# A change to a kernel

A Trainium2 kernel in Tile for eight cores. Each change is traced through the code before it is run; then its result is given, and at the end why.

## The inputs

From the reference program:

~~~python
D_MODEL = 1024
BATCH = 1
SEQ = 1024
DEPTH = 1
N_SB_HEADS = 8
SB_HEAD_DIM = 64
SB_WIDTH = N_SB_HEADS * SB_HEAD_DIM
POOL_WINDOWS = (2, 4, 8, 16)
N_POOL_GROUPS = len(POOL_WINDOWS)
POOL_GROUP_DIM = 128
POOL_WIDTH = N_POOL_GROUPS * POOL_GROUP_DIM
MIX_WIDTH = SB_WIDTH + POOL_WIDTH
IN_PROJ_WIDTH = 3 * SB_WIDTH + POOL_WIDTH
Q_BLOCK = 128
N_EXPERT_GROUPS = 4
EXPERTS_PER_GROUP = 4
N_EXPERTS = N_EXPERT_GROUPS * EXPERTS_PER_GROUP
TOP_K_IN_GROUP = 2
EXPERT_HIDDEN = 512
DEEPNORM_ALPHA = (2.0 * DEPTH) ** 0.25
DEEPNORM_BETA = (8.0 * DEPTH) ** -0.25
LN_EPS = 1e-5
N_MOD = 6
kernel_name = "hybrid_stickbreak_pool_hmoe_deepnorm_adaln"
_drawn_inputs = setup_float32
def setup_float32(seed: int = 0) -> dict:
    key = jax.random.key(0)
    ks = jax.random.split(key, 20)
    f32 = jnp.float32
    n = lambda k, shape, s: jax.random.normal(k, shape, f32) * s
    d = D_MODEL
    w_in = n(ks[4], (DEPTH, d, IN_PROJ_WIDTH), d ** -0.5)
    v_cols = jnp.zeros((IN_PROJ_WIDTH,), f32).at[2 * SB_WIDTH:3 * SB_WIDTH].set(1.0)
    w_in = w_in * (1.0 + (DEEPNORM_BETA - 1.0) * v_cols)
    return {
        "x": n(ks[0], (BATCH, SEQ, d), 1.0),
        "c": n(ks[1], (BATCH, d), 1.0),
        "w_ada": n(ks[2], (DEPTH, d, N_MOD * d), 0.1 * d ** -0.5),
        "b_ada": n(ks[3], (DEPTH, N_MOD * d), 0.01),
        "w_in": w_in,
        "w_pool": n(ks[5], (DEPTH, N_POOL_GROUPS, POOL_GROUP_DIM, POOL_GROUP_DIM), POOL_GROUP_DIM ** -0.5),
        "pool_scale": 1.0 + n(ks[6], (DEPTH, POOL_WIDTH), 0.05),
        "w_out": n(ks[7], (DEPTH, MIX_WIDTH, d), DEEPNORM_BETA * MIX_WIDTH ** -0.5),
        "ln1_g": 1.0 + n(ks[8], (DEPTH, d), 0.02),
        "ln1_b": n(ks[9], (DEPTH, d), 0.02),
        "w_router_group": n(ks[10], (DEPTH, d, N_EXPERT_GROUPS), d ** -0.5),
        "b_router_group": n(ks[11], (DEPTH, N_EXPERT_GROUPS), 0.01),
        "w_router_expert": n(ks[12], (DEPTH, d, N_EXPERTS), d ** -0.5),
        "b_router_expert": n(ks[13], (DEPTH, N_EXPERTS), 0.01),
        "w_gate": n(ks[14], (DEPTH, N_EXPERTS, d, EXPERT_HIDDEN), d ** -0.5),
        "w_up": n(ks[15], (DEPTH, N_EXPERTS, d, EXPERT_HIDDEN), DEEPNORM_BETA * d ** -0.5),
        "w_down": n(ks[16], (DEPTH, N_EXPERTS, EXPERT_HIDDEN, d), DEEPNORM_BETA * EXPERT_HIDDEN ** -0.5),
        "ln2_g": 1.0 + n(ks[17], (DEPTH, d), 0.02),
        "ln2_b": n(ks[18], (DEPTH, d), 0.02),
    }
def setup_float32(seed=0):
    import zlib
    import numpy as np
    out = dict(_drawn_inputs(seed))
    spreads = {}
    factors = {'b_ada': 6.167,
     'pool_scale': 3.402,
     'ln1_g': 24.574,
     'ln1_b': 23.372,
     'b_router_group': 200.0,
     'b_router_expert': 200.0,
     'ln2_g': 23.757,
     'ln2_b': 23.998,
     'w_router_expert': 19.226,
     'w_router_group': 6.523,
     'w_gate': 5.814,
     'w_up': 5.431,
     'w_down': 5.434}
    for name, (base, spread) in spreads.items():
        noise = np.random.default_rng([zlib.crc32(name.encode()), seed]).standard_normal(out[name].shape)
        drawn = base * np.exp(spread * noise) if base else spread * noise
        out[name] = __import__('jax').numpy.asarray(drawn.astype(out[name].dtype))
    for name, factor in factors.items():
        out[name] = (out[name] * factor).astype(out[name].dtype)
    return out
def setup_inputs():
    return {k: jnp.asarray(v).astype(jnp.bfloat16) for k, v in setup_float32(0).items()}
~~~

## The kernel

This version passes the check below.

~~~python
import numpy as np
import concourse.bass as bass
from concourse import mybir
F32 = mybir.dt.float32
F16 = mybir.dt.float16
BF = mybir.dt.bfloat16
U32 = mybir.dt.uint32
ACT = mybir.ActivationFunctionType
OP = mybir.AluOpType
AX = mybir.AxisListType
ALPHA = 2.0 ** 0.25
EPS = 1e-5
GROUPS = [list(range(8))]
CAP = 40
def input_shard_spec():
    ax = ("core_a", "core_b", "hbm")
    return {
        "x": (None, ax, None),
        "c": (None, ax),
        "w_ada": (None, ax, None),
    }
def _pool_consts():
    b = np.zeros((4, 128, 3, 128), np.float32)
    for g, w in enumerate((2, 4, 8, 16)):
        for t in range(128):
            for s in range(128):
                if 0 <= t - s < w:
                    b[g, s, 0, t] = 1.0 / w
                    b[g, s, 2, t] = 1.0 / min(t + 1, w)
                if 0 <= t + 128 - s < w:
                    b[g, s, 1, t] = 1.0 / w
            b[g, t, 0, t] -= 1.0
            b[g, t, 2, t] -= 1.0
    return b.astype(np.float16)
def kernel(tc, ins, outs):
    from contextlib import ExitStack
    nc = tc.nc
    V, S, T, G, SY = nc.vector, nc.scalar, nc.tensor, nc.gpsimd, nc.sync
    pid = nc.partition_id()
    idx = np.arange(128)
    poolc = nc.inline_tensor(_pool_consts(), name="poolc")
    tri_np = np.zeros((128, 5, 128), np.float16)
    tri_np[:, 0, :] = -1.0 * (idx[:, None] >= idx[None, :])
    tri_np[:, 1, :] = -1.0
    tri_np[:, 2, :] = np.eye(128)
    tri_np[:, 3, :] = (idx[:, None] <= idx[None, :])
    tri_np[:, 4, :] = -30000.0 * (idx[:, None] >= idx[None, :])
    tric = nc.inline_tensor(tri_np, name="tric")
    eyec = nc.inline_tensor(np.eye(128, dtype=np.float32), name="eyec")
    iotac = nc.inline_tensor(np.tile(np.arange(1, CAP + 1, dtype=np.float16)[None, :], (128, 16)), name="iotac")
    misc_np = np.zeros((128, 16), np.float32)
    misc_np[:, 0:16] = np.arange(16)[None, :]
    miscc = nc.inline_tensor(misc_np, name="miscc")
    with ExitStack() as ctx:
        ep = ctx.enter_context
        cst = ep(tc.tile_pool(name="cst", bufs=1))
        wk = ep(tc.tile_pool(name="wk", bufs=2))
        wka = ep(tc.tile_pool(name="wka", bufs=4))
        big = ep(tc.tile_pool(name="big", bufs=1))
        psA = ep(tc.tile_pool(name="psA", bufs=6, space=bass.MemoryType.PSUM))
        psO = ep(tc.tile_pool(name="psO", bufs=2, space=bass.MemoryType.PSUM))
        def pst(name, shape=(128, 512), dt=F32):
            return psA.tile(list(shape), dt, name=name, tag="a")
        xo = big.tile([128, 1024], BF, name="xo")
        SY.dma_start(out=xo[:], in_=ins["x"][0])
        tri = cst.tile([128, 5, 128], F16, name="tri")
        S.dma_start(out=tri[:], in_=tric[:, :, :])
        cT = cst.tile([128, 1], BF, name="cT")
        S.dma_start(out=cT[:], in_=ins["c"].rearrange("a p -> p a"))
        wada = big.tile([128, 6144], BF, name="wada", tag="sp")
        SY.dma_start(out=wada[:, 0:2048], in_=ins["w_ada"][0, :, 0:2048])
        bad = cst.tile([48, 128], BF, name="bad")
        S.dma_start(out=bad[:], in_=ins["b_ada"].rearrange("a (t p) -> (a t) p", p=128))
        win = big.tile([128, 8, 4, 64], BF, name="win", tag="win")
        wsrc = ins["w_in"][0].rearrange("(k p) (s c) -> p k s c", p=128, c=512)
        for s in range(4):
            SY.dma_start(out=win[:, :, s, :], in_=wsrc[:, :, s, bass.ds(pid * 64, 64)])
        ident16 = tri[:, 2, :]
        idb = cst.tile([128, 128], BF, name="idb")
        G.tensor_copy(idb[:], ident16)
        half = cst.tile([128, 8], F32, name="half")
        G.memset(half[:], -0.5)
        warm = cst.tile([128, 8], F32, name="warm")
        G.memset(warm[:], 1.0)
        G.tensor_tensor(warm[:, 0:1], warm[:, 0:1], half[:, 0:1], OP.pow)
        def stats(srcs, nm, eps):
            s6 = cst.tile([128, len(srcs), 6], F32, name=nm + "s")
            mvx = cst.tile([128, 2], F32, name=nm + "m")
            rr = cst.tile([128, 1], F32, name=nm + "r")
            for h, a in enumerate(srcs):
                V.bn_stats(s6[:, h, :], a)
            V.bn_aggr(mvx[:], s6[:])
            V.tensor_scalar(rr[:], mvx[:, 1:2], eps, None, OP.add)
            G.tensor_tensor(rr[:], rr[:], half[:, 0:1], OP.pow)
            return mvx[:, 0:1], rr[:, 0:1]
        mu0, rr0 = stats([xo[:, 0:512], xo[:, 512:1024]], "l0", EPS)
        xn = big.tile([128, 1024], F16, name="xn", tag="xn")
        xT = big.tile([128, 8, 128], F16, name="xT", tag="xT")
        xg = [big.tile([128, 8, 4, 128], F16, name="xg%d" % h, tag="xg%d" % h) for h in range(2)]
        for h in range(2):
            V.tensor_scalar(xn[:, h * 512:(h + 1) * 512], xo[:, h * 512:(h + 1) * 512], mu0, rr0, OP.subtract, OP.mult)
            pt = pst("pt", (128, 4, 128), F16)
            for i in range(4):
                k = h * 4 + i
                T.transpose(pt[:, i, :], xn[:, k * 128:(k + 1) * 128], ident16)
            (S.copy if h else V.tensor_copy)(xT[:, h * 4:(h + 1) * 4], pt[:])
        cs = cst.tile([128, 1], F16, name="cs")
        S.activation(cs[:], cT[:], ACT.Silu)
        pbd = pst("pbd", (128, 48), BF)
        T.transpose(pbd[:], bad[:], idb[0:48, 0:48])
        bsc = cst.tile([128, 48], F32, name="bsc")
        V.tensor_scalar(bsc[:], pbd[:], 0.125, None, OP.mult)
        mym = cst.tile([128, 48], F32, name="mym")
        modA = cst.tile([128, 8, 16], F32, name="modA")
        modB = cst.tile([128, 8, 32], F32, name="modB")
        mp = cst.tile([128, 48], F32, name="mp")
        def matvec(t0, t1):
            pm = pst("pm")
            for t in range(t0, t1):
                T.matmul(pm[:, t:t + 1], wada[:, t * 128:(t + 1) * 128], cs[:, 0:1], start=True, stop=True)
            V.tensor_tensor(mym[:, t0:t1], pm[:, t0:t1], bsc[:, t0:t1], OP.add)
        wbot = big.tile([128, 4, 1024], BF, name="wbot")
        wtop = big.tile([128, 4, 1024], BF, name="wtop", tag="wt")
        wpl = cst.tile([64, 8, 128], BF, name="wpl")
        psc = cst.tile([128, 4], BF, name="psc")
        psc32 = cst.tile([128, 4], F32, name="psc32")
        lnr = big.tile([128, 4, 1024], BF, name="lnr")
        bm = cst.tile([128, 3, 128], F16, name="bm")
        with tc.collective(replica_groups=GROUPS, shared_outs=[xg[0][:], xg[1][:], modA[:]], sems=3) as cc:
            rA, r0, r1 = cc.sems
            matvec(0, 16)
            iA = cc.remote_dma_broadcast_einops(modA[:], mym[:, 0:16], remote_sem=rA, repeat="R p f -> S p R f")
            i0 = cc.remote_dma_broadcast_einops(xg[0][:].rearrange("p r k t -> p r (k t)"), xT[:, 0:4].rearrange("p k t -> p (k t)"), remote_sem=r0, repeat="R p f -> S p R f")
            i1 = cc.remote_dma_broadcast_einops(xg[1][:].rearrange("p r k t -> p r (k t)"), xT[:, 4:8].rearrange("p k t -> p (k t)"), remote_sem=r1, repeat="R p f -> S p R f")
            cc.wait_inc(rA, iA, acquire=[modA[:]])
            for t in (wada[0:1, 2048:2049], wbot[0:1, 0, 0:1], wtop[:, 0, 0:1], lnr[:, 0, 0:1], wpl[0:1, 0, 0:1], bm[0:1, 0, 0:1]):
                G.tensor_copy(t, modA[0:t.shape[0], 0, 0:1])
            SY.dma_start(out=wada[:, 2048:], in_=ins["w_ada"][0, :, 2048:])
            SY.dma_start(out=bm[:], in_=poolc[bass.ds(pid // 2, 1), :, :, :].rearrange("o p a b -> p (o a) b"))
            SY.dma_start(out=wpl[:], in_=ins["w_pool"][0].rearrange("g (h c) e -> c (g h) e", c=64))
            SY.dma_start(out=psc[:], in_=ins["pool_scale"].rearrange("a (g e) -> e (a g)", e=128))
            SY.dma_start(out=wbot[:], in_=ins["w_out"][0, 512:1024, :].rearrange("(g p) n -> p g n", p=128))
            for r in range(8):
                SY.dma_start(out=wtop[16 * r:16 * r + 16], in_=ins["w_out"][0, 64 * r:64 * r + 64, :].rearrange("(h q) n -> q h n", q=16))
            V.tensor_reduce(mp[:, 0:16], modA[:].rearrange("p r t -> p t r"), AX.X, OP.add)
            cc.wait_inc(r0, i0, acquire=[xg[0][:]])
            cc.wait_inc(r1, i1, acquire=[xg[1][:]])
        V.tensor_scalar(mp[:, 8:16], mp[:, 8:16], 1.0, None, OP.add)
        sh16 = cst.tile([128, 8], F16, name="sh16")
        V.tensor_copy(sh16[:], mp[:, 0:8])
        sc1 = mp[:, 8:16]
        ws = big.tile([128, 8, 256], F16, name="ws", tag="ws")
        for k in range(8):
            if k % 3 < 2:
                V.tensor_scalar(ws[:, k], win[:, k].rearrange("p s c -> p (s c)"), sc1[:, k:k + 1], None, OP.mult)
            else:
                S.activation(ws[:, k], win[:, k].rearrange("p s c -> p (s c)"), ACT.Copy, scale=sc1[:, k:k + 1])
        pb = pst("pb")
        for j in range(2):
            for k in range(8):
                T.matmul(pb[:, j:j + 1], win[:, k, 2 * j:2 * j + 2, :].rearrange("p s c -> p (s c)"), sh16[:, k:k + 1], start=(k == 0), stop=(k == 7))
        bqk = cst.tile([128, 2], F32, name="bqk")
        V.tensor_copy(bqk[:], pb[:, 0:2])
        S.activation(warm[:, 1:2], warm[:, 0:1], ACT.Softplus)
        def keep_warm(n, lhsT, rhs):
            pwm = pst("pwm")
            for i in range(n):
                T.matmul(pwm[:], lhsT, rhs, start=True, stop=True)
        keep_warm(10, ws[:, 0, 0:128], xn[:, 0:512])
        qT = big.tile([128, 1024], F16, name="qT")
        G.memset(qT[64:128], 0.0)
        kT = big.tile([128, 1024], F16, name="kT")
        G.memset(kT[64:128], 0.0)
        pq = [pst("pq%d" % h) for h in range(2)]
        for kh in range(2):
            for h in range(2):
                for i in range(4):
                    k = kh * 4 + i
                    T.matmul(pq[h][:], ws[:, k, 0:128], xg[kh][:, 4 * h:4 * h + 4, i, :], start=(k == 0), stop=(k == 7))
        for h in range(2):
            V.tensor_scalar(qT[0:64, h * 512:(h + 1) * 512], pq[h][0:64], bqk[0:64, 0:1], 0.125, OP.add, OP.mult)
            S.activation(kT[0:64, h * 512:(h + 1) * 512], pq[h][64:128], ACT.Identity, bias=bqk[64:128, 0:1])
        vp = big.tile([128, 8, 128], F16, name="vp")
        vpT = big.tile([128, 1024], F16, name="vpT")
        def proj_vp(h):
            pv = pst("pv")
            for k in range(8):
                T.matmul(pv[:], ws[:, k, 128:256], xg[k // 4][:, 4 * h:4 * h + 4, k % 4, :], start=(k == 0), stop=(k == 7))
            V.tensor_scalar(vpT[:, h * 512:(h + 1) * 512], pv[:], bqk[:, 1:2], None, OP.add)
        def turn_vp(h):
            pt = pst("ptv", (128, 4, 128), F16)
            for i in range(4):
                T.transpose(pt[:, i, :], vpT[:, h * 512 + i * 128:h * 512 + (i + 1) * 128], ident16)
            V.tensor_copy(vp[:, h * 4:(h + 1) * 4, :], pt[:])
        spt = big.tile([128, 4608], F16, name="spt", tag="sp")
        sst = big.tile([128, 3584], F16, name="sst", tag="ss")
        offs, n0 = {}, 0
        for h in range(2):
            for kb in range(4 * h + 4):
                offs[kb, h] = n0 - max(kb * 128, h * 512)
                n0 += (h + 1) * 512 - max(kb * 128, h * 512)
        offs2, n0 = {}, 0
        for h in range(2):
            for kb in range(4 * h + 3):
                a = max((kb + 1) * 128, h * 512)
                offs2[kb, h] = n0 - a
                n0 += (h + 1) * 512 - a
        def sp(kb, h, a, e):
            o = offs[kb, h]
            return spt[:, o + a:o + e]
        def ss(kb, h, a, e):
            o = offs2[kb, h]
            return sst[:, o + a:o + e]
        def rng(kb, h):
            lo = kb * 128
            return lo, max(lo, h * 512), (h + 1) * 512
        def logits(pz, kb, h, last):
            lo, a, e = rng(kb, h)
            o = h * 512
            dg = lo >= h * 512
            T.matmul(pz[:, a - o:], kT[:, lo:lo + 128], qT[:, a:e], start=True, stop=(last and not dg))
            if dg:
                T.matmul(pz[:, a - o:a - o + 128], ident16, tri[:, 4, :], start=False, stop=last)
        def soft(h, kbs):
            for kb in kbs:
                lo, a, e = rng(kb, h)
                pz = pst("pz")
                logits(pz, kb, h, True)
                S.activation(sp(kb, h, a, e), pz[:, a - h * 512:], ACT.Softplus)
                if kb > 0:
                    if lo >= h * 512:
                        V.tensor_copy(ss(kb - 1, h, a, a + 128), sp(kb, h, a, a + 128))
                        if a + 128 < e:
                            V.tensor_tensor(ss(kb - 1, h, a + 128, e), ss(kb, h, a + 128, e), sp(kb, h, a + 128, e), OP.add)
                    else:
                        V.tensor_tensor(ss(kb - 1, h, a, e), ss(kb, h, a, e), sp(kb, h, a, e), OP.add)
        po = [psO.tile([128, 512], F32, name="po%d" % h, tag="o") for h in range(2)]
        def weights(h, kb):
            o = h * 512
            lo, a, e = rng(kb, h)
            pz = pst("pz2")
            logits(pz, kb, h, False)
            a2 = a + 128 if lo >= o else a
            T.matmul(pz[:, a - o:], tri[:, 0, :], sp(kb, h, a, e), start=False, stop=(a2 >= e))
            if a2 < e:
                T.matmul(pz[:, a2 - o:], tri[:, 1, :], ss(kb, h, a2, e), start=False, stop=True)
            at = wka.tile([128, 512], F16, name="at")
            S.activation(at[:, a - o:], pz[:, a - o:], ACT.Exp)
            return h, kb, at
        def values(h, kb, at):
            o = h * 512
            lo, a, e = rng(kb, h)
            T.matmul(po[h][:, a - o:], vp[:, kb, :], at[:, a - o:], start=(kb == 0), stop=(kb == 4 * h + 3))
        snd = big.tile([64, 8, 128], F16, name="snd", tag="xT")
        sndp = big.tile([64, 8, 128], F16, name="sndp")
        def pool(h):
            pp = pst("pp")
            for i in range(4):
                b = h * 4 + i
                o = pp[0:64, i * 128:(i + 1) * 128]
                if b == 0:
                    T.matmul(o, vp[:, 0, 64:128], bm[:, 2, :], start=True, stop=True)
                else:
                    T.matmul(o, vp[:, b, 64:128], bm[:, 0, :], start=True, stop=False)
                    T.matmul(o, vp[:, b - 1, 64:128], bm[:, 1, :], start=False, stop=True)
            V.tensor_copy(sndp[:, h * 4:(h + 1) * 4].rearrange("p s t -> p (s t)"), pp[0:64])
        wr = cst.tile([128, 8, 20], BF, name="wr")
        br = cst.tile([128, 20], BF, name="br")
        iot = cst.tile([128, 16, CAP], F16, name="iot")
        msc = cst.tile([128, 16], F32, name="msc")
        eye32 = cst.tile([128, 128], F32, name="eye32")
        wg = big.tile([128, 2, 8, 512], BF, name="wg", tag="wg")
        wu = big.tile([128, 2, 8, 512], BF, name="wu")
        wd = big.tile([128, 2, 4, 1024], BF, name="wd")
        SY.dma_start(out=wr[:, :, 0:4], in_=ins["w_router_group"][0].rearrange("(k p) n -> p k n", p=128))
        SY.dma_start(out=wr[:, :, 4:20], in_=ins["w_router_expert"][0].rearrange("(k p) n -> p k n", p=128))
        SY.dma_start(out=br[:, 0:4], in_=ins["b_router_group"][0:1, :].to_broadcast([128, 4]))
        SY.dma_start(out=br[:, 4:20], in_=ins["b_router_expert"][0:1, :].to_broadcast([128, 16]))
        SY.dma_start(out=iot[:].rearrange("p a b -> p (a b)"), in_=iotac[:, :])
        SY.dma_start(out=msc[:], in_=miscc[:, :])
        SY.dma_start(out=eye32[:], in_=eyec[:, :])
        for t in (wg[0:1, 0, 0, 0:1], wu[0:1, 0, 0, 0:1], wd[0:1, 0, 0, 0:1]):
            G.tensor_copy(t, modA[0:1, 0, 0:1])
        for j, n in enumerate(("ln1_g", "ln1_b", "ln2_g", "ln2_b")):
            SY.dma_start(out=lnr[:, j, :], in_=ins[n][0:1, :].to_broadcast([128, 1024]))
        def load_expert(x):
            SY.dma_start(out=wg[:, x], in_=ins["w_gate"][0, bass.ds(pid + 8 * x, 1)].rearrange("o (k p) n -> p (o k) n", p=128))
            SY.dma_start(out=wu[:, x], in_=ins["w_up"][0, bass.ds(pid + 8 * x, 1)].rearrange("o (k p) n -> p (o k) n", p=128))
            SY.dma_start(out=wd[:, x], in_=ins["w_down"][0, bass.ds(pid + 8 * x, 1)].rearrange("o (k p) n -> p (o k) n", p=128))
        load_expert(0)
        G.tensor_copy(psc32[:], psc[:])
        soft(0, (3, 2, 1, 0))
        with tc.collective(replica_groups=GROUPS, shared_outs=[modB[:]], sems=1) as cc:
            (rB,) = cc.sems
            matvec(16, 48)
            iB = cc.remote_dma_broadcast_einops(modB[:], mym[:, 16:48], remote_sem=rB, repeat="R p f -> S p R f")
            cc.wait_inc(rB, iB, acquire=[modB[:]])
        proj_vp(0)
        soft(1, (7, 6, 5, 4))
        turn_vp(0)
        proj_vp(1)
        soft(1, (3, 2))
        turn_vp(1)
        soft(1, (1, 0))
        V.tensor_reduce(mp[:, 16:48], modB[:].rearrange("p r t -> p t r"), AX.X, OP.add)
        V.tensor_scalar(mp[:, 16:24], mp[:, 16:24], 1.0, None, OP.add)
        V.tensor_scalar(mp[:, 32:48], mp[:, 32:48], 1.0, None, OP.add)
        gt1, sh2, sc2, gt2 = [mp[:, 8 * s:8 * s + 8] for s in (2, 3, 4, 5)]
        grow = big.tile([128, 2, 1024], F16, name="grow")
        g16 = cst.tile([128, 16], F16, name="g16")
        V.tensor_scalar(g16[:, 0:8], gt1, 1.0 / ALPHA, None, OP.mult)
        V.tensor_scalar(g16[:, 8:16], gt2, 1.0 / ALPHA, None, OP.mult)
        def build_grow(j):
            for h in range(2):
                pg = pst("pg")
                for i in range(4):
                    k = j * 8 + h * 4 + i
                    T.matmul(pg[:, i * 128:(i + 1) * 128], g16[:, k:k + 1].to_broadcast([128, 128]), ident16, start=True, stop=True)
                V.tensor_copy(grow[:, j, h * 512:(h + 1) * 512], pg[:])
        wbg = big.tile([128, 4, 1024], F16, name="wbg", tag="wbg")
        wtg = big.tile([128, 4, 1024], F16, name="wtg")
        wr32 = cst.tile([128, 8, 20], F32, name="wr32")
        wrm = cst.tile([128, 8, 24], F32, name="wrm")
        brr = cst.tile([128, 24], F32, name="brr")
        csum = cst.tile([128, 24], F32, name="csum")
        ones = cst.tile([128, 1], F32, name="ones")
        G.memset(wrm[:], 0.0)
        G.memset(brr[:], -3.0e38)
        G.memset(ones[:], 1.0)
        def build_router():
            V.tensor_copy(wr32[:], wr[:])
            V.tensor_tensor(wrm[:, :, 0:4], wr32[:, :, 0:4], sc2.unsqueeze(2).to_broadcast([128, 8, 4]), OP.mult)
            V.tensor_tensor(wrm[:, :, 8:24], wr32[:, :, 4:20], sc2.unsqueeze(2).to_broadcast([128, 8, 16]), OP.mult)
            pbr = pst("pbr", (128, 64))
            for k in range(8):
                T.matmul(pbr[:, 0:20], sh2[:, k:k + 1].to_broadcast([128, 128]), wr32[:, k, :], start=(k == 0), stop=(k == 7))
            for k in range(8):
                T.matmul(pbr[:, 32:56], ones[:].to_broadcast([128, 128]), wrm[:, k, :], start=(k == 0), stop=(k == 7))
            V.tensor_tensor(brr[:, 0:4], pbr[:, 0:4], br[:, 0:4], OP.add)
            V.tensor_tensor(brr[:, 8:24], pbr[:, 4:20], br[:, 4:20], OP.add)
            V.tensor_copy(csum[:], pbr[:, 32:56])
        todo = [(h, kb) for h in range(2) for kb in range(4 * h + 4)]
        queue = []
        for n, (h, kb) in enumerate(todo):
            queue.append(weights(h, kb))
            if n == 1:
                pool(0)
                pool(1)
            if n == 3:
                rcvp = big.tile([64, 8, 128], F16, name="rcvp")
                with tc.collective(replica_groups=GROUPS, shared_outs=[rcvp[:]], sems=1) as cc:
                    (recv,) = cc.sems
                    inc = cc.remote_dma_broadcast_einops(rcvp[:], sndp[:], remote_sem=recv, rearrange="R p S f -> S p R f")
                    cc.wait_inc(recv, inc, acquire=[rcvp[:]])
            if n == 4:
                build_grow(0)
                V.tensor_tensor(wbg[:], wbot[:], grow[:, 0:1, :].to_broadcast([128, 4, 1024]), OP.mult)
            if len(queue) > 2:
                values(*queue.pop(0))
                if n == 5:
                    V.tensor_copy(snd[:, 0:4].rearrange("p s t -> p (s t)"), po[0][0:64])
        while queue:
            values(*queue.pop(0))
        V.tensor_tensor(wtg[:], wtop[:], grow[:, 0:1, :].to_broadcast([128, 4, 1024]), OP.mult)
        V.tensor_copy(snd[:, 4:8].rearrange("p s t -> p (s t)"), po[1][0:64])
        rcv = big.tile([128, 4, 128], F16, name="rcv")
        with tc.collective(replica_groups=GROUPS, shared_outs=[rcv[:]], sems=1) as cc:
            (recv,) = cc.sems
            inc = cc.remote_dma_broadcast_einops(rcv[:], snd[:], remote_sem=recv, rearrange="R (h q) S f -> S (R q) h f", sizes={"q": 16})
            cc.wait_inc(recv, inc, acquire=[rcv[:]])
        build_router()
        build_grow(1)
        for t in (wg[0:1, 1, 0, 0:1], wu[0:1, 1, 0, 0:1], wd[0:1, 1, 0, 0:1]):
            G.tensor_copy(t, rcv[0:1, 0, 0:1])
        load_expert(1)
        pmt = pst("pmt", (128, 4, 128))
        mT = big.tile([128, 4, 128], F16, name="mT")
        for g in range(4):
            for u in range(2):
                T.matmul(pmt[:, g, :], wpl[:, 2 * g + u, :], rcvp[:, 2 * g + u, :], start=(u == 0), stop=(u == 1))
        for g in range(4):
            V.tensor_scalar(mT[:, g, :], pmt[:, g, :], psc32[:, g:g + 1], None, OP.mult)
        pmix = [pst("pmix") for h in range(2)]
        for h in range(2):
            sl = slice(h * 512, (h + 1) * 512)
            T.matmul(pmix[h][:], idb[:], xo[:, sl], start=True, stop=False)
            for g in range(4):
                T.matmul(pmix[h][:], mT[:, g, :], wbg[:, g, sl], start=False, stop=False)
        for h in range(2):
            sl = slice(h * 512, (h + 1) * 512)
            for r in range(4):
                T.matmul(pmix[h][:], rcv[:, r, :], wtg[:, r, sl], start=False, stop=(r == 3))
        mu, rr = stats([pmix[0][:], pmix[1][:]], "l1", EPS / ALPHA ** 2)
        x1 = big.tile([128, 1024], F32, name="x1", tag="win")
        for h in range(2):
            sl = slice(h * 512, (h + 1) * 512)
            V.scalar_tensor_tensor(x1[:, sl], pmix[h][:], mu, lnr[:, 0, sl], OP.subtract, OP.mult)
            V.scalar_tensor_tensor(x1[:, sl], x1[:, sl], rr, lnr[:, 1, sl], OP.mult, OP.add)
        xnT = big.tile([128, 8, 128], F32, name="xnT", tag="ws")
        pl = psO.tile([128, 512], F32, name="pl", tag="o")
        for h in range(2):
            sl = slice(h * 512, (h + 1) * 512)
            pt = pst("ptr", (128, 4, 128))
            for i in range(4):
                k = h * 4 + i
                T.transpose(pt[:, i, :], x1[:, k * 128:(k + 1) * 128], eye32[:])
            S.copy(xnT[:, h * 4:(h + 1) * 4], pt[:])
            for i in range(4):
                k = h * 4 + i
                T.matmul(pl[:, 0:24], xnT[:, k, :], wrm[:, k, :], start=(k == 0), stop=(k == 7))
        mu2, rr2 = stats([x1[:, 0:512], x1[:, 512:1024]], "l2", EPS)
        xn16 = big.tile([128, 1024], F16, name="xn16", tag="xn")
        nmr = cst.tile([128, 1], F32, name="nmr")
        V.scalar_tensor_tensor(nmr[:], mu2, -1.0, rr2, OP.mult, OP.mult)
        for h in range(2):
            sl = slice(h * 512, (h + 1) * 512)
            S.activation(xn16[:, sl], x1[:, sl], ACT.Identity, bias=nmr[:], scale=rr2)
        lgt = cst.tile([128, 24], F32, name="lgt")
        lg = cst.tile([128, 24], F32, name="lg")
        V.scalar_tensor_tensor(lgt[:], csum[:], nmr[:, 0:1], brr[:], OP.mult, OP.add)
        V.scalar_tensor_tensor(lg[:], pl[:, 0:24], rr2, lgt[:], OP.mult, OP.add)
        gm = cst.tile([128, 4], F32, name="gm")
        gs = cst.tile([128, 8], F32, name="gs")
        g8 = lg[:, 0:8]
        gv = cst.tile([128, 8], F32, name="gv")
        gi = cst.tile([128, 8], U32, name="gi")
        V.max(gv[:], g8)
        V.max_index(gi[:], gv[:], g8)
        V.tensor_scalar(gs[:, 1:2], gv[:, 0:1], -1.0, None, OP.mult)
        S.activation(gm[:], lg[:, 0:4], ACT.Exp, bias=gs[:, 1:2], accum_out=gs[:, 2:3])
        gif = cst.tile([128, 8], F32, name="gif")
        V.tensor_copy(gif[:], gi[:])
        pen = cst.tile([128, 4], F32, name="pen")
        V.tensor_scalar(pen[:], msc[:, 0:4], gif[:, 0:1], -3.0e38, OP.not_equal, OP.mult)
        em = cst.tile([128, 16], F32, name="em")
        V.tensor_tensor(em[:].rearrange("p (g j) -> p g j", g=4), lg[:, 8:24].rearrange("p (g j) -> p g j", g=4), pen[:].unsqueeze(2).to_broadcast([128, 4, 4]), OP.add)
        ev = cst.tile([128, 8], F32, name="ev")
        ei = cst.tile([128, 8], U32, name="ei")
        V.max(ev[:], em[:])
        V.max_index(ei[:], ev[:], em[:])
        eif = cst.tile([128, 8], F32, name="eif")
        V.tensor_copy(eif[:], ei[:])
        c1 = cst.tile([128, 16], F32, name="c1")
        c2 = cst.tile([128, 16], F32, name="c2")
        sel = cst.tile([128, 16], F16, name="sel")
        V.tensor_scalar(c1[:], msc[:, 0:16], eif[:, 0:1], None, OP.is_equal)
        V.tensor_scalar(c2[:], msc[:, 0:16], eif[:, 1:2], None, OP.is_equal)
        V.tensor_tensor(sel[:], c1[:], c2[:], OP.add)
        prk = pst("prk", (128, 16))
        T.matmul(prk[:], tri[:, 3, :], sel[:], start=True, stop=True)
        rk = cst.tile([128, 16], F16, name="rk")
        V.tensor_tensor(rk[:], prk[:], sel[:], OP.mult)
        oh = big.tile([128, 16, CAP], F16, name="oh")
        for x in range(2):
            V.tensor_tensor(oh[:, 8 * x:8 * x + 8], iot[:, 0:8], rk[:, 8 * x:8 * x + 8].unsqueeze(2).to_broadcast([128, 8, CAP]), OP.is_equal)
        eSt = big.tile([128, 2, 8, 8, CAP], F16, name="eS", tag="wt")
        eS = [eSt[:, x] for x in range(2)]
        eR = [big.tile([128, 8, 8, CAP], F16, name="eR%d" % x, tag="xg%d" % x) for x in range(2)]
        NS = 8 * CAP
        GR = ((0, 16), (16, 16), (32, 8))
        yr = big.tile([128, 2, 3, 1024], BF, name="yr", tag="sp")
        with tc.collective(replica_groups=GROUPS, shared_outs=[eR[0][:], eR[1][:]], sems=2) as cc:
            incs = []
            for x in range(2):
                for k in range(8):
                    pe = pst("pe", (128, 8, CAP))
                    T.matmul(pe[:], xn16[:, k * 128:(k + 1) * 128], oh[:, 8 * x:8 * x + 8, :], start=True, stop=True)
                    if k % 2:
                        V.tensor_scalar(eSt[:, x, :, k, :], pe[:], sc2[:, k:k + 1], sh2[:, k:k + 1], OP.mult, OP.add)
                    else:
                        S.activation(eSt[:, x, :, k, :], pe[:], ACT.Identity, bias=sh2[:, k:k + 1], scale=sc2[:, k:k + 1])
                incs.append(cc.remote_dma_broadcast_einops(eR[x][:].rearrange("p r k j -> p r (k j)"), eSt[:, x].rearrange("p r k j -> p r (k j)"), remote_sem=cc.sems[x], rearrange="R p S f -> S p R f"))
            for x in range(2):
                cc.wait_inc(cc.sems[x], incs[x], acquire=[eR[x][:]])
        d2 = cst.tile([128, 4], F32, name="d2")
        V.tensor_tensor(d2[:, 0:1], ev[:, 1:2], ev[:, 0:1], OP.subtract)
        S.activation(d2[:, 1:2], d2[:, 0:1], ACT.Exp)
        V.tensor_scalar(d2[:, 2:3], d2[:, 1:2], 1.0, gs[:, 2:3], OP.add, OP.mult)
        w12 = cst.tile([128, 2], F32, name="w12")
        V.reciprocal(w12[:, 0:1], d2[:, 2:3])
        V.tensor_tensor(w12[:, 1:2], w12[:, 0:1], d2[:, 1:2], OP.mult)
        wsel = cst.tile([128, 16], F16, name="wsel")
        V.tensor_scalar(c1[:], c1[:], w12[:, 0:1], None, OP.mult)
        V.scalar_tensor_tensor(wsel[:], c2[:], w12[:, 1:2], c1[:], OP.mult, OP.add)
        ohw = big.tile([128, 2, CAP, 8], F16, name="ohw")
        for x in range(2):
            G.tensor_tensor(ohw[:, x].rearrange("p j s -> p s j"), oh[:, 8 * x:8 * x + 8], wsel[:, 8 * x:8 * x + 8].unsqueeze(2).to_broadcast([128, 8, CAP]), OP.mult)
        WT = big.tile([128, 2, 3, 128], F16, name="WT")
        with tc.collective(replica_groups=GROUPS, shared_outs=[yr[:]], sems=6) as cc:
            incs = []
            for x in range(2):
                hT = big.tile([128, 4, CAP, 8], BF, name="hT%d" % x)
                for m in range(4):
                    pgt = pst("pgt", (128, 8, CAP))
                    pup = pst("pup", (128, 8, CAP))
                    for k in range(8):
                        T.matmul(pgt[:], wg[:, x, k, m * 128:(m + 1) * 128], eR[x][:, :, k, :], start=(k == 0), stop=(k == 7))
                    for k in range(8):
                        T.matmul(pup[:], wu[:, x, k, m * 128:(m + 1) * 128], eR[x][:, :, k, :], start=(k == 0), stop=(k == 7))
                    sg = wk.tile([128, 8, CAP], F32, name="sg")
                    S.activation(sg[:], pgt[:], ACT.Silu)
                    V.tensor_tensor(hT[:, m].rearrange("p j r -> p r j"), sg[:], pup[:], OP.mult)
                for g, (j0, q) in enumerate(GR):
                    M = 8 * q
                    ye = wk.tile([128, 1024], BF, name="ye%d" % g)
                    for h in range(2):
                        py = pst("py")
                        for m in range(4):
                            T.matmul(py[0:M], hT[:, m, j0:j0 + q, :].rearrange("p j r -> p (j r)"), wd[:, x, m, h * 512:(h + 1) * 512], start=(m == 0), stop=(m == 3))
                        V.tensor_tensor(ye[0:M, h * 512:(h + 1) * 512], py[0:M], grow[0:M, 1, h * 512:(h + 1) * 512], OP.mult)
                    incs.append(cc.remote_dma_broadcast_einops(yr[0:M, x, g, :], ye[0:M, :], remote_sem=cc.sems[x * 3 + g], rearrange="R (q S) f -> S (q R) f", sizes={"q": q}))
                    pw = pst("pwt", (128, 128), F16)
                    T.transpose(pw[0:M], ohw[:, x, j0:j0 + q, :].rearrange("p j s -> p (j s)"), ident16)
                    S.copy(WT[0:M, x, g, :], pw[0:M])
            for i in range(6):
                M = 8 * GR[i % 3][1]
                cc.wait_inc(cc.sems[i], incs[i], acquire=[yr[0:M, i // 3, i % 3, :]])
        eyex = cst.tile([128, 128], F32, name="eyex")
        G.tensor_copy(eyex[:, 0:1], eSt[:, 1, 0, 0, 0:1])
        G.tensor_copy(eyex[:], eye32[:])
        pc = [psO.tile([128, 512], F32, name="pc%d" % h, tag="o") for h in range(2)]
        for h in range(2):
            sl = slice(h * 512, (h + 1) * 512)
            T.matmul(pc[h][:], eyex[:], x1[:, sl], start=True, stop=False)
        for x in range(2):
            for g in range(3):
                M = 8 * GR[g][1]
                for h in range(2):
                    sl = slice(h * 512, (h + 1) * 512)
                    T.matmul(pc[h][:], WT[0:M, x, g, :], yr[0:M, x, g, sl], start=False, stop=(x == 1 and g == 2))
        mu3, rr3 = stats([pc[0][:], pc[1][:]], "l3", EPS / ALPHA ** 2)
        ob = big.tile([128, 1024], BF, name="ob")
        t2 = big.tile([128, 1024], F32, name="t2", tag="ss")
        for h in range(2):
            sl = slice(h * 512, (h + 1) * 512)
            V.scalar_tensor_tensor(t2[:, sl], pc[h][:], mu3, lnr[:, 2, sl], OP.subtract, OP.mult)
            V.scalar_tensor_tensor(ob[:, sl], t2[:, sl], rr3, lnr[:, 3, sl], OP.mult, OP.add)
        oa = big.tile([128, 8, 1024], BF, name="oa", tag="wg")
        with tc.collective(replica_groups=GROUPS, shared_outs=[oa[:]], sems=1) as cc:
            (recv,) = cc.sems
            inc = cc.remote_dma_broadcast_einops(oa[:], ob[:], remote_sem=recv, repeat="R p f -> S p R f")
            cc.wait_inc(recv, inc, acquire=[oa[:]])
        SY.dma_start(out=outs[0][0].rearrange("(r p) f -> p r f", p=128), in_=oa[:])
~~~

## The check

Each version is built for the chip and then run in the instruction-level simulator with its race detector on. The run must end, and the outputs must be finite and agree with the reference within bounds. A version can fail by a data race, a semaphore race, a deadlock, NaN or inf, wrong values, a read of memory that it has not written, or a refusal by the build. The simulator fills memory that was never written with NaN and refuses most reads of bytes that still belong to an earlier tile. Tile gives a tile its slot at its first write; tiles of one tag take their slots in the order in which the code first writes them, while other ready work may be reordered; a deadlock over slots is found when the kernel is built. The race detector takes semaphore waits and drains, with what follows from them, as order. Queue order serves between TensorE's matmuls and transposes, except in the row-tile case below; on another engine it does not order a compute instruction's write after an earlier compute instruction's read, whatever the distance. It also counts as data races, when nothing orders them, two engines on one PSUM bank and 32-partition quadrant, reads included; two matmuls from different row tiles of one tiling mode into one bank and quadrant; and two Pool instructions in which different Q7 cores both read or both write the same 16 partitions, the cores being counted from each operand's start partition. A wait on an engine's compute instruction covers its earlier compute instructions. Most reads of SBUF or PSUM bytes last written under another tensor's name are refused, padding included.

## Change 1, to the kernel above

~~~diff
--- before.py
+++ after.py
@@ -1,6 +1,7 @@
 import numpy as np
 import concourse.bass as bass
 from concourse import mybir
+from concourse.libnrt import TRN2_NUM_CORES_PER_NODE, PhysicalAddress, get_dma_mask_from_physical, logical_to_physical_core_id
 F32 = mybir.dt.float32
 F16 = mybir.dt.float16
 BF = mybir.dt.bfloat16
@@ -12,6 +13,10 @@
 EPS = 1e-5
 GROUPS = [list(range(8))]
 CAP = 40
+def _to_rank0(logical, node):
+    me = logical_to_physical_core_id(logical, node, trn_type="TRN2")
+    dst = logical_to_physical_core_id(logical - logical % 8, node, trn_type="TRN2")
+    return me, dst, get_dma_mask_from_physical(me, dst)
 def input_shard_spec():
     ax = ("core_a", "core_b", "hbm")
     return {
@@ -104,6 +109,10 @@
                 k = h * 4 + i
                 T.transpose(pt[:, i, :], xn[:, k * 128:(k + 1) * 128], ident16)
             (S.copy if h else V.tensor_copy)(xT[:, h * 4:(h + 1) * 4], pt[:])
+        def keep_warm(n, lhsT, rhs):
+            pwm = pst("pwm")
+            for i in range(n):
+                T.matmul(pwm[:], lhsT, rhs, start=True, stop=True)
         cs = cst.tile([128, 1], F16, name="cs")
         S.activation(cs[:], cT[:], ACT.Silu)
         pbd = pst("pbd", (128, 48), BF)
@@ -126,15 +135,26 @@
         psc32 = cst.tile([128, 4], F32, name="psc32")
         lnr = big.tile([128, 4, 1024], BF, name="lnr")
         bm = cst.tile([128, 3, 128], F16, name="bm")
+        wr = cst.tile([128, 8, 20], BF, name="wr")
+        br = cst.tile([128, 20], BF, name="br")
+        iot = cst.tile([128, 16, CAP], F16, name="iot")
+        msc = cst.tile([128, 16], F32, name="msc")
+        eye32 = cst.tile([128, 128], F32, name="eye32")
         with tc.collective(replica_groups=GROUPS, shared_outs=[xg[0][:], xg[1][:], modA[:]], sems=3) as cc:
             rA, r0, r1 = cc.sems
             matvec(0, 16)
+            keep_warm(9, ident16, tri[:, 0:4, :])
             iA = cc.remote_dma_broadcast_einops(modA[:], mym[:, 0:16], remote_sem=rA, repeat="R p f -> S p R f")
             i0 = cc.remote_dma_broadcast_einops(xg[0][:].rearrange("p r k t -> p r (k t)"), xT[:, 0:4].rearrange("p k t -> p (k t)"), remote_sem=r0, repeat="R p f -> S p R f")
             i1 = cc.remote_dma_broadcast_einops(xg[1][:].rearrange("p r k t -> p r (k t)"), xT[:, 4:8].rearrange("p k t -> p (k t)"), remote_sem=r1, repeat="R p f -> S p R f")
             cc.wait_inc(rA, iA, acquire=[modA[:]])
-            for t in (wada[0:1, 2048:2049], wbot[0:1, 0, 0:1], wtop[:, 0, 0:1], lnr[:, 0, 0:1], wpl[0:1, 0, 0:1], bm[0:1, 0, 0:1]):
-                G.tensor_copy(t, modA[0:t.shape[0], 0, 0:1])
+            for t in (wada[0:1, 2048:2049], wbot[0:1, 0, 0:1], wtop[:, 0, 0:1], lnr[:, :, 0:1], wpl[0:1, 0, 0:1], bm[0:1, 0, 0:1], psc[0:1, 0:1], wr[0:1, 0, 0:5], br[0:1, 0:5], iot[0:1, 0, 0:1], msc[0:1, 0:1], eye32[0:1, 0:1]):
+                src = modA[0:t.shape[0], 0, 0:1]
+                if t.shape[-1] == 5:
+                    src = modA[0:1, 0, 0:5]
+                if len(t.shape) == 3:
+                    src = modA[:, 0, 0:4].unsqueeze(2)
+                V.tensor_copy(t, src)
             SY.dma_start(out=wada[:, 2048:], in_=ins["w_ada"][0, :, 2048:])
             SY.dma_start(out=bm[:], in_=poolc[bass.ds(pid // 2, 1), :, :, :].rearrange("o p a b -> p (o a) b"))
             SY.dma_start(out=wpl[:], in_=ins["w_pool"][0].rearrange("g (h c) e -> c (g h) e", c=64))
@@ -162,10 +182,6 @@
         bqk = cst.tile([128, 2], F32, name="bqk")
         V.tensor_copy(bqk[:], pb[:, 0:2])
         S.activation(warm[:, 1:2], warm[:, 0:1], ACT.Softplus)
-        def keep_warm(n, lhsT, rhs):
-            pwm = pst("pwm")
-            for i in range(n):
-                T.matmul(pwm[:], lhsT, rhs, start=True, stop=True)
         keep_warm(10, ws[:, 0, 0:128], xn[:, 0:512])
         qT = big.tile([128, 1024], F16, name="qT")
         G.memset(qT[64:128], 0.0)
@@ -264,11 +280,6 @@
                     T.matmul(o, vp[:, b, 64:128], bm[:, 0, :], start=True, stop=False)
                     T.matmul(o, vp[:, b - 1, 64:128], bm[:, 1, :], start=False, stop=True)
             V.tensor_copy(sndp[:, h * 4:(h + 1) * 4].rearrange("p s t -> p (s t)"), pp[0:64])
-        wr = cst.tile([128, 8, 20], BF, name="wr")
-        br = cst.tile([128, 20], BF, name="br")
-        iot = cst.tile([128, 16, CAP], F16, name="iot")
-        msc = cst.tile([128, 16], F32, name="msc")
-        eye32 = cst.tile([128, 128], F32, name="eye32")
         wg = big.tile([128, 2, 8, 512], BF, name="wg", tag="wg")
         wu = big.tile([128, 2, 8, 512], BF, name="wu")
         wd = big.tile([128, 2, 4, 1024], BF, name="wd")
@@ -280,7 +291,7 @@
         SY.dma_start(out=msc[:], in_=miscc[:, :])
         SY.dma_start(out=eye32[:], in_=eyec[:, :])
         for t in (wg[0:1, 0, 0, 0:1], wu[0:1, 0, 0, 0:1], wd[0:1, 0, 0, 0:1]):
-            G.tensor_copy(t, modA[0:1, 0, 0:1])
+            V.tensor_copy(t, modA[0:1, 0, 0:1])
         for j, n in enumerate(("ln1_g", "ln1_b", "ln2_g", "ln2_b")):
             SY.dma_start(out=lnr[:, j, :], in_=ins[n][0:1, :].to_broadcast([128, 1024]))
         def load_expert(x):
@@ -355,21 +366,19 @@
             if n == 4:
                 build_grow(0)
                 V.tensor_tensor(wbg[:], wbot[:], grow[:, 0:1, :].to_broadcast([128, 4, 1024]), OP.mult)
+                V.tensor_tensor(wtg[:], wtop[:], grow[:, 0:1, :].to_broadcast([128, 4, 1024]), OP.mult)
             if len(queue) > 2:
                 values(*queue.pop(0))
-                if n == 5:
-                    V.tensor_copy(snd[:, 0:4].rearrange("p s t -> p (s t)"), po[0][0:64])
         while queue:
             values(*queue.pop(0))
-        V.tensor_tensor(wtg[:], wtop[:], grow[:, 0:1, :].to_broadcast([128, 4, 1024]), OP.mult)
-        V.tensor_copy(snd[:, 4:8].rearrange("p s t -> p (s t)"), po[1][0:64])
+        S.copy(snd[:, 0:4].rearrange("p s t -> p (s t)"), po[0][0:64])
+        V.tensor_copy(snd[:, 4:6].rearrange("p s t -> p (s t)"), po[1][0:64, 0:256])
+        S.copy(snd[:, 6:8].rearrange("p s t -> p (s t)"), po[1][0:64, 256:512])
         rcv = big.tile([128, 4, 128], F16, name="rcv")
         with tc.collective(replica_groups=GROUPS, shared_outs=[rcv[:]], sems=1) as cc:
             (recv,) = cc.sems
             inc = cc.remote_dma_broadcast_einops(rcv[:], snd[:], remote_sem=recv, rearrange="R (h q) S f -> S (R q) h f", sizes={"q": 16})
             cc.wait_inc(recv, inc, acquire=[rcv[:]])
-        build_router()
-        build_grow(1)
         for t in (wg[0:1, 1, 0, 0:1], wu[0:1, 1, 0, 0:1], wd[0:1, 1, 0, 0:1]):
             G.tensor_copy(t, rcv[0:1, 0, 0:1])
         load_expert(1)
@@ -379,7 +388,7 @@
             for u in range(2):
                 T.matmul(pmt[:, g, :], wpl[:, 2 * g + u, :], rcvp[:, 2 * g + u, :], start=(u == 0), stop=(u == 1))
         for g in range(4):
-            V.tensor_scalar(mT[:, g, :], pmt[:, g, :], psc32[:, g:g + 1], None, OP.mult)
+            S.activation(mT[:, g, :], pmt[:, g, :], ACT.Copy, scale=psc32[:, g:g + 1])
         pmix = [pst("pmix") for h in range(2)]
         for h in range(2):
             sl = slice(h * 512, (h + 1) * 512)
@@ -390,6 +399,7 @@
             sl = slice(h * 512, (h + 1) * 512)
             for r in range(4):
                 T.matmul(pmix[h][:], rcv[:, r, :], wtg[:, r, sl], start=False, stop=(r == 3))
+        build_router()
         mu, rr = stats([pmix[0][:], pmix[1][:]], "l1", EPS / ALPHA ** 2)
         x1 = big.tile([128, 1024], F32, name="x1", tag="win")
         for h in range(2):
@@ -485,6 +495,7 @@
         ohw = big.tile([128, 2, CAP, 8], F16, name="ohw")
         for x in range(2):
             G.tensor_tensor(ohw[:, x].rearrange("p j s -> p s j"), oh[:, 8 * x:8 * x + 8], wsel[:, 8 * x:8 * x + 8].unsqueeze(2).to_broadcast([128, 8, CAP]), OP.mult)
+        build_grow(1)
         WT = big.tile([128, 2, 3, 128], F16, name="WT")
         with tc.collective(replica_groups=GROUPS, shared_outs=[yr[:]], sems=6) as cc:
             incs = []
@@ -529,15 +540,29 @@
                     sl = slice(h * 512, (h + 1) * 512)
                     T.matmul(pc[h][:], WT[0:M, x, g, :], yr[0:M, x, g, sl], start=False, stop=(x == 1 and g == 2))
         mu3, rr3 = stats([pc[0][:], pc[1][:]], "l3", EPS / ALPHA ** 2)
-        ob = big.tile([128, 1024], BF, name="ob")
-        t2 = big.tile([128, 1024], F32, name="t2", tag="ss")
-        for h in range(2):
-            sl = slice(h * 512, (h + 1) * 512)
-            V.scalar_tensor_tensor(t2[:, sl], pc[h][:], mu3, lnr[:, 2, sl], OP.subtract, OP.mult)
-            V.scalar_tensor_tensor(ob[:, sl], t2[:, sl], rr3, lnr[:, 3, sl], OP.mult, OP.add)
-        oa = big.tile([128, 8, 1024], BF, name="oa", tag="wg")
-        with tc.collective(replica_groups=GROUPS, shared_outs=[oa[:]], sems=1) as cc:
-            (recv,) = cc.sems
-            inc = cc.remote_dma_broadcast_einops(oa[:], ob[:], remote_sem=recv, repeat="R p f -> S p R f")
-            cc.wait_inc(recv, inc, acquire=[oa[:]])
-        SY.dma_start(out=outs[0][0].rearrange("(r p) f -> p r f", p=128), in_=oa[:])
+        nm3 = cst.tile([128, 1], F32, name="nm3")
+        V.scalar_tensor_tensor(nm3[:], mu3, -1.0, rr3, OP.mult, OP.mult)
+        ob = big.tile([128, 2, 512], BF, name="ob")
+        t2 = big.tile([128, 2, 512], F16, name="t2", tag="ss")
+        for h in range(2):
+            sl = slice(h * 512, (h + 1) * 512)
+            S.activation(t2[:, h], pc[h][:], ACT.Identity, bias=nm3[:], scale=rr3)
+            V.tensor_tensor(t2[:, h], t2[:, h], lnr[:, 2, sl], OP.mult)
+            V.tensor_tensor(ob[:, h], t2[:, h], lnr[:, 3, sl], OP.add)
+        oa = big.tile([128, 2, 8, 512], BF, name="oa", tag="wg")
+        node = TRN2_NUM_CORES_PER_NODE
+        same = all(_to_rank0(k, 0) == _to_rank0(k, 1) for k in range(node))
+        with tc.collective(replica_groups=GROUPS, shared_outs=[oa[:]], sems=2) as cc:
+            for arm in tc.SwitchCoreId([mybir.EngineType.Pool], n=node if same else 4 * node):
+                r = arm.logical % 8
+                first = arm.logical - r
+                me, dst, mask = _to_rank0(arm.logical, arm.node_id_4)
+                pa = PhysicalAddress.from_phys(dst)
+                for h in range(2):
+                    cc.remote_dma(oa[:, h, r, :], ob[:, h, :], remote_sem=cc.sems[h], pid=pa.pnc, routing_id=pa.rid, dma_engine_mask=mask)
+                if r == 0:
+                    total = sum(bin(_to_rank0(first + k, arm.node_id_4)[2]).count("1") for k in range(8))
+                    for h in range(2):
+                        cc.wait_inc(cc.sems[h], total, acquire=[oa[:, h]])
+        for h in range(2):
+            SY.dma_start(out=outs[0][0, :, h * 512:(h + 1) * 512].rearrange("(r p) f -> p r f", p=128), in_=oa[:, h])
~~~

### Trace

1. Hunks in order.
   - Imports and `_to_rank0` are added: pure Python core mapping and DMA mask.
   - `keep_warm` moves up and gains a call with 9 matmuls; it takes one PSUM tile of tag "a".
   - `wr`, `br`, `iot`, `msc`, `eye32` are declared earlier.
   - The token copies after `rA` move from Pool to VectorE and cover more tiles. The `wg`/`wu`/`wd` tokens move likewise.
   - `wtg` is built at n == 4.
   - `snd` is filled after the loop, by ScalarE and VectorE.
   - `build_router` moves after the `pmix` matmuls, and `build_grow(1)` after `ohw`.
   - `mT` moves to ScalarE.
   - The tail has new `nm3`, `t2` in fp16, `ob` and `oa` split by halves, and sends to rank 0 only on two semaphores.

2. `keep_warm(9, ident16, tri[:, 0:4, :])`: is the operand legal? lhsT is [128,128] F16 and rhs is [128,4,128], 512 columns, so out `pwm` [128,512] F32 fills one 2 KiB bank. The projection already pairs a [128,512] output with a [128,4,128] operand. `tri` is loaded by DMA. Each matmul has start and stop, and nothing reads `pwm`. In tag "a" the first writes run pt, pt, pbd, pm, pwm: five tiles for six slots, so none has to wait.

3. Token shapes.
   - `wtop[:, 0, 0:1]` is [128,1] and takes `modA[0:128, 0, 0:1]`.
   - `lnr[:, :, 0:1]` is [128,4,1], so the last `if` gives `modA[:, 0, 0:4].unsqueeze(2)`, also [128,4,1].
   - `wr[0:1, 0, 0:5]` and `br[0:1, 0:5]` are [1,5] with source `modA[0:1, 0, 0:5]`. Column 4 reaches the second DMA (4:20) as well, so both loads follow the token.
   - `iot[0:1, 0, 0:1]`, `msc`, `eye32` and `psc` are [1,1].

   Every token byte is overwritten by its own load: lnr by j = 0..3, wr by 0:4 and 4:20, psc whole. Does any consumer read a token instead? Each consumer is coded after its load, and Tile carries the write-to-read dependency. `modA` is read after `cc.wait_inc(rA, iA, acquire=[modA[:]])`. VectorE may read and write SBUF with a cast.

4. `wtg` at n == 4 reads `wtop`, loaded in the first collective, and `grow[:, 0:1, :]`, written by `build_grow(0)` two lines before. `wtg` has its own tag. `eSt` takes tag "wt" later, after the only reader of `wtop`. Closed in code order.

5. `snd`: `po[0]` is complete after kb = 3 and `po[1]` after kb = 7, and all three copies follow the drained queue. `snd[:, 0:4]` flattened is [64,512], `4:6` is [64,256] and `6:8` is [64,256], so all eight blocks are covered. VectorE and ScalarE both read the bank of `po[1]`, partitions 0–63. Could that collide? The Trainium skill's PSUM page makes even read against read on one bank and quadrant an error. Here both go through the one tile `po[1]`, whose same-bank accesses by two engines Tile serialises. Tag "o" goes po0, po1, pl, pc0, pc1, and `pl` is first written well after these reads.

6. `S.activation(mT[:, g, :], pmt[:, g, :], ACT.Copy, scale=psc32[:, g:g + 1])`: a per-partition scale with Copy already serves `ws`. `psc32` is F32 [128,4], written by Pool after `psc` loads. The four `pmt` groups run one after another in disjoint columns, so a later start clears no unfinished group.

7. `build_router()` now writes `wrm`, `brr` and `csum` after `pmix`. Their readers outside `build_router()`, the `pl` matmuls and `lgt`, come later. Live tag "a" tiles there are pmt, pmix0, pmix1 and pbr, four of six. `build_grow(1)` writes `grow[:, 1]` before `ye` reads it; its two pg tiles follow the sixteen pe tiles, each released by its evacuation. No cycle appears.

8. Final norm: nm3 = -mu·r, then Identity(r·z + nm3) = (z-mu)·r, times g, plus b, the same formula. Magnitudes are about 5·25 = 125 at most, far inside fp16, and rounding near 2^-11 is finer than the bf16 output. t2 needs 2 KiB in tag "ss", sized 7 KiB. `stats` reads pc on VectorE and `nm3` follows from it, so ScalarE reads later.

9. Gather count. For r = 0, 1, 7 the destination is `oa[:, h, r, :]`, [128,512], from `ob[:, h, :]`, the same shape; the eight slices fill each `oa[:, h]`. Each semaphore belongs to one half. `total` sums the popcounts of the same eight masks the senders use, with `first` = logical - r, so target and senders agree if each masked engine posts one increment. The Trainium skill does not say how a masked remote DMA counts. Only rank 0 waits, and only rank 0 is incremented. `oa` is 16 KiB, equal to `wg`, whose last reader is the expert phase; entry by `shared_outs=[oa[:]]` governs reuse as for the other shared tiles.

10. The output store runs on every core: `in_=oa[:, h]`. On ranks 1–7 no peer writes `oa` and no wait runs. Is that a stale read? The slot was last filled as `wg`, and the check refuses most reads of bytes under another name. What `shared_outs` does to ownership of the tile on a core that receives nothing is not in the printed lines, nor which cores' outputs are compared. If stores from ranks 1–7 are examined, the result is G, or F by values. The concentration on `logical - logical % 8` fits an output taken from rank 0. This stays the one open risk.

11. Store on rank 0: `outs[0][0, :, h*512:(h+1)*512]` rearranged is [128,8,512], matching `oa[:, h]`. The two halves are disjoint in DRAM and each is acquired by its own wait.

12. Weighing: steps 2–9 and 11 leave no race, shape error or cycle. Step 10 is the serious possibility and would appear as G. The riskiest new access on rank 0, the read of `oa[:, h]`, is closed by `cc.wait_inc(cc.sems[h], total, acquire=[oa[:, h]])`. The forecast is a narrow pass, with the unwritten `oa` on ranks 1–7 as the likeliest way to fail.

Verdict before the run: it passes the check (chance of passing: 60 in 100).

### Result

The version read memory that it had not written, or went out of bounds.

~~~text
concourse.bass_interp.WorkerFailure: Worker process crashed during simulation: 2 (exit code 1), 3 (exit code 1), 4 (exit code 1), 5 (exit code 1), 6 (exit code 1), 7 (exit code 1), 8 (exit code 1)
Worker 2 raised RuntimeError: Attempt to read data for sbuf tensor oa_1181 (id: 137) accessed memory that's potentially conflicting with
- wg_329 (line 283, id: 51)
(The other workers' errors are in this exception's `raised`, and on stderr.)
~~~

## Why change 1 failed

Another version passed the same check. Against the failing version:

~~~diff
--- before.py
+++ after.py
@@ -553,7 +553,7 @@
         node = TRN2_NUM_CORES_PER_NODE
         same = all(_to_rank0(k, 0) == _to_rank0(k, 1) for k in range(node))
         with tc.collective(replica_groups=GROUPS, shared_outs=[oa[:]], sems=2) as cc:
-            for arm in tc.SwitchCoreId([mybir.EngineType.Pool], n=node if same else 4 * node):
+            for arm in tc.SwitchCoreId([mybir.EngineType.Pool, mybir.EngineType.SP], n=node if same else 4 * node):
                 r = arm.logical % 8
                 first = arm.logical - r
                 me, dst, mask = _to_rank0(arm.logical, arm.node_id_4)
@@ -564,5 +564,4 @@
                     total = sum(bin(_to_rank0(first + k, arm.node_id_4)[2]).count("1") for k in range(8))
                     for h in range(2):
                         cc.wait_inc(cc.sems[h], total, acquire=[oa[:, h]])
-        for h in range(2):
-            SY.dma_start(out=outs[0][0, :, h * 512:(h + 1) * 512].rearrange("(r p) f -> p r f", p=128), in_=oa[:, h])
+                        SY.dma_start(out=outs[0][0, :, h * 512:(h + 1) * 512].rearrange("(r p) f -> p r f", p=128), in_=oa[:, h])
~~~

Every send targets `dst`, the physical core of `logical - logical % 8`, so only rank 0's `oa` receives data, and `cc.wait_inc(...)` stands under `if r == 0:`. The closing `SY.dma_start(... in_=oa[:, h])` sits after the switch and runs on all eight cores. On the other seven nothing writes `oa`. It shares `tag="wg"` with `wg`; each is 16 KiB per partition (2·8·512·2 bytes), so the store reads bytes last written as `wg`. That is the message: a read of `oa_1181` conflicting with `wg_329`, in workers 2 to 8, leaving out worker 1 (likely rank 0).

The deciding rule comes from the check and the message: most reads of bytes last written under another tensor's name are refused, this one included. `shared_outs` did not lift it for a core that receives nothing.

The repair moves the store into the `r == 0` arm and adds `mybir.EngineType.SP` to the switch, presumably because the store issues from SP. Seven cores then read no `oa`: a cure.

On a chip those seven cores would store leftover expert weights to their `outs[0]`. Whether that harms depends on whether those outputs are used or shared, which no printed line settles; the passing repair leaves them unwritten.

The trace in hindsight. Step 10 found the place, `in_=oa[:, h]` on ranks 1–7, and the stale `wg` bytes. It then left the matter open, resting on unseen `shared_outs` ownership and on which outputs are compared. Neither was needed: the refusal happens at the read, and the printed check says "Most reads of SBUF or PSUM bytes last written under another tensor's name are refused". The DMA outside the switch, the single destination and the shared tag were all printed. Step 12 ranked this as the likeliest failure yet forecast a pass.

Step 9's "Only rank 0 waits" and step 10's "no wait runs" are also wrong. Here `cc.wait_inc` executes nothing by itself; it makes later accesses to `oa[:, h]` wait for the count. The store after the switch therefore waits on every core for the largest count that any arm announced, and the join raises the semaphores of the other seven cores to that count. That wait brings no data into their `oa`, so it does not prevent the stale read. Step 2's "has to wait" count of five tag-"a" tiles is correct. The unchanged kernel was protected because `repeat="R p f -> S p R f"` pushed `ob` to every core, so each `oa` was written before its store.

To carry over. When a broadcast becomes a send to one rank, check every later read of the receive buffer on the ranks that no longer receive, especially where its tag reuses another tile's slot.
